# A change to a kernel

A Trainium2 kernel in Tile. Each change is traced through the code before it is run; then its result is given, and at the end why.

## The inputs

From the reference program:

~~~python
D_MODEL = 1024
BATCH = 1
SEQ = 512
DEPTH = 2
GRID_W = 64
CTX_LEN = 256
HEAD_DIM = 64
NA_HEADS = D_MODEL // 2 // HEAD_DIM
NA_WIN_ROWS = 8
NA_WIN_COLS = 16
DIFF_HEAD_DIM = 64
DIFF_V_DIM = 2 * DIFF_HEAD_DIM
DIFF_HEADS = D_MODEL // 2 // DIFF_V_DIM
NA_WIDTH = NA_HEADS * HEAD_DIM
DIFF_QK_WIDTH = DIFF_HEADS * 2 * DIFF_HEAD_DIM
DIFF_V_WIDTH = DIFF_HEADS * DIFF_V_DIM
ATTN_IN_WIDTH = 3 * NA_WIDTH + 2 * DIFF_QK_WIDTH + DIFF_V_WIDTH
ATTN_OUT_WIDTH = NA_WIDTH + DIFF_V_WIDTH
ATTN_SPLITS = [NA_WIDTH, 2 * NA_WIDTH, 3 * NA_WIDTH,
               3 * NA_WIDTH + DIFF_QK_WIDTH, 3 * NA_WIDTH + 2 * DIFF_QK_WIDTH]
CONV_WIDTH = 3
D_FF = 2816
ROPE_THETA = 10000.0
ATTN_BLOCK = 128
N_MOD = 9
N_ATTN_LAYERS = (DEPTH + 1) // 2
N_CONV_LAYERS = DEPTH // 2
EPS = 1e-6
NEG_INF = -1e30
kernel_name = "hybrid_natten_diffattn_shortconv_macaron_dit"
_drawn_inputs = setup_inputs
def setup_inputs(seed: int = 0) -> dict:
    key = jax.random.key(seed)
    ks = jax.random.split(key, 20)
    nrm = lambda k, shape, s: jax.random.normal(k, shape, jnp.float32) * s
    D = D_MODEL
    return {
        "x": nrm(ks[0], (BATCH, SEQ, D), 1.0),
        "c": nrm(ks[1], (BATCH, D), 1.0),
        "ctx": nrm(ks[2], (BATCH, CTX_LEN, D), 1.0),
        "c_ctx": nrm(ks[3], (D,), 1.0),
        "mod_w": nrm(ks[4], (DEPTH, D, N_MOD * D), D ** -0.5),
        "mod_b": nrm(ks[5], (DEPTH, N_MOD * D), 0.01),
        "norm_g": 1.0 + nrm(ks[6], (DEPTH, 3, D), 0.1),
        "ffn_w_gate": nrm(ks[7], (DEPTH, 2, D, D_FF), D ** -0.5),
        "ffn_w_up": nrm(ks[8], (DEPTH, 2, D, D_FF), D ** -0.5),
        "ffn_w_down": nrm(ks[9], (DEPTH, 2, D_FF, D), D_FF ** -0.5),
        "attn_w_in": nrm(ks[10], (N_ATTN_LAYERS, D, ATTN_IN_WIDTH), D ** -0.5),
        "attn_w_out": nrm(ks[11], (N_ATTN_LAYERS, ATTN_OUT_WIDTH, D), ATTN_OUT_WIDTH ** -0.5),
        "na_rpb": nrm(ks[12], (N_ATTN_LAYERS, NA_HEADS, 2 * NA_WIN_ROWS - 1, 2 * NA_WIN_COLS - 1), 0.2),
        "diff_lambda": nrm(ks[13], (N_ATTN_LAYERS, 4, DIFF_HEAD_DIM), 0.1),
        "diff_subln_g": 1.0 + nrm(ks[14], (N_ATTN_LAYERS, DIFF_V_DIM), 0.1),
        "conv_w_in": nrm(ks[15], (N_CONV_LAYERS, D, 3 * D), D ** -0.5),
        "conv_w_out": nrm(ks[16], (N_CONV_LAYERS, D, D), D ** -0.5),
        "conv_w": nrm(ks[17], (N_CONV_LAYERS, CONV_WIDTH, D), CONV_WIDTH ** -0.5),
        "final_g": 1.0 + nrm(ks[18], (D,), 0.1),
    }
def setup_inputs(seed=0):
    import zlib
    import numpy as np
    out = dict(_drawn_inputs(seed))
    spreads = {}
    factors = {'na_rpb': 4.622, 'diff_lambda': 8.0}
    for name, (base, spread) in spreads.items():
        noise = np.random.default_rng([zlib.crc32(name.encode()), seed]).standard_normal(out[name].shape)
        drawn = base * np.exp(spread * noise) if base else spread * noise
        out[name] = __import__('jax').numpy.asarray(drawn.astype(out[name].dtype))
    for name, factor in factors.items():
        out[name] = (out[name] * factor).astype(out[name].dtype)
    return out
~~~

## The kernel

This version passes the check below.

~~~python
import math
import numpy as np
import concourse.bass as bass
import concourse.tile as tile
from concourse import mybir
from concourse.masks import make_identity
F32 = mybir.dt.float32
F32R = mybir.dt.float32r
AF = mybir.ActivationFunctionType
ALU = mybir.AluOpType
AX = mybir.AxisListType
PSUM = bass.MemoryType.PSUM
P = 128
D = 1024
KD = D // P
N = 512
NC = 256
NT = N + NC
DFF = 2816
NF = DFF // P
ROWS = 8
GRID_W = 64
EPS = 1e-6
LAM_INIT = 0.8 - 0.6 * math.exp(-0.3 * 0)
BLOCKS = [(0, 4), (4, 4), (8, 4), (12, 6), (18, 4)]
BLOCKS0 = [(0, 6), (6, 6), (12, 6), (18, 4)]
SEG_LAT = (0, N)
SEG_CTX = (N, NT)
def build(tc, A, out):
    nc = tc.nc
    from contextlib import ExitStack
    with ExitStack() as es:
        const = es.enter_context(tc.tile_pool(name="const", bufs=1))
        sm = es.enter_context(tc.tile_pool(name="small", bufs=1))
        wp = es.enter_context(tc.tile_pool(name="w", bufs=1))
        dp = es.enter_context(tc.tile_pool(name="data", bufs=1))
        pp = es.enter_context(tc.tile_pool(name="ps", bufs=1, space=PSUM))
        dr = es.enter_context(tc.tile_pool(name="dram", bufs=1, space=bass.MemoryType.DRAM))
        cnt = [0]
        def uid(s):
            cnt[0] += 1
            return f"{s}{cnt[0]}"
        BUFS = {"xn": 16, "h": 12, "P": 4,
                "x": 12, "sc": 2, "pj": 6, "pv": 4, "P1": 4, "aux": 4}
        def dt_(tag, shape=(P, N), dtype=F32):
            return dp.tile(list(shape), dtype, tag=tag, bufs=BUFS[tag], name=uid(tag))
        def tt_(tag, shape=(P, NT), dtype=F32):
            return dp.tile(list(shape), dtype, tag=tag, bufs=BUFS[tag], name=uid(tag))
        def tmp(n):
            if n > 256:
                return dt_("pj")
            return dp.tile([P, 256], F32, tag="nh", bufs=10, name=uid("nh"))
        turn = [0]
        def acc(tag=None):
            if tag is None:
                turn[0] ^= 1
                tag = ("pj", "pv")[turn[0]]
            return pp.tile([P, N], F32, tag=tag, bufs=2, name=uid("acc"))
        def acc2(shape=(P, 2 * N)):
            return pp.tile(list(shape), F32, tag="S", bufs=2, name=uid("S"))
        def small(n, dtype=F32, bufs=1, tag=None):
            t = tag or uid("s")
            return sm.tile([P, n], dtype, tag=t, bufs=bufs, name=uid("sm"))
        wl_eng = [nc.vector]
        def load_w(src, n=1024):
            raw = wp.tile([P, 1024], F32, tag="raw", bufs=2, name=uid("raw"))
            nc.sync.dma_start(raw[:, :n], src)
            hi = wp.tile([P, 1024], F32R, tag="wh", bufs=3, name=uid("wh"))
            lo = wp.tile([P, 1024], F32R, tag="wl", bufs=3, name=uid("wl"))
            nc.scalar.activation(hi[:, :n], raw[:, :n], AF.Copy)
            wl_eng[0].tensor_tensor(lo[:, :n], raw[:, :n], hi[:, :n], op=ALU.subtract)
            return hi, lo
        def split(hi, lo, src, scale=None):
            if scale is None:
                nc.scalar.activation(hi, src, AF.Copy)
                nc.vector.tensor_tensor(lo, src, hi, op=ALU.subtract)
            else:
                nc.scalar.activation(hi, src, AF.Copy, scale=scale)
                nc.vector.scalar_tensor_tensor(lo, src, scale, hi, op0=ALU.mult, op1=ALU.subtract)
        last_mm = [None]
        def after_mm(i):
            tc.add_manual_dep(i.ins, last_mm[0].ins.name,
                              mybir.DependencyInfo(mybir.DependencyClass.NoSync, mybir.DependencyReason.DATA),
                              reason="pace")
        def mm3(outs, w, x, segs, first, last):
            (wh, wl), (xh, xl) = w, x
            for ti, (a, b) in enumerate(((wh, xh), (wh, xl), (wl, xh))):
                for o, (s0, s1) in zip(outs, segs):
                    last_mm[0] = nc.tensor.matmul(o, a, b[:, s0:s1], start=first and ti == 0, stop=last and ti == 2)
        def kslice(w, k):
            return tuple(t[:, k * P:(k + 1) * P] for t in w)
        ident = const.tile([P, P], F32, name="ident")
        make_identity(nc, ident)
        ones = const.tile([P, P], F32, name="ones")
        nc.vector.memset(ones, 1.0)
        epsb = const.tile([P, 1], F32, name="epsb")
        nc.vector.memset(epsb, EPS)
        x = [dt_("x") for _ in range(KD)]
        xc = [dt_("x") for _ in range(KD // 2)]
        XC = [xc[k // 2][:, (k % 2) * NC:(k % 2 + 1) * NC] for k in range(KD)]
        sc = {}
        def load_c(nm):
            sc[nm] = [dt_("sc" if nm == "c" else "pv") for _ in range(2)]
            for h in range(2):
                nc.sync.dma_start(sc[nm][h], A[nm][h * N:(h + 1) * N].partition_broadcast(P))
            for h in range(2):
                nc.scalar.activation(sc[nm][h], sc[nm][h], AF.Silu)
        load_c("c")
        for k in range(KD):
            nc.sync.dma_start(x[k], A["xT"][:, k, :])
        modb = const.tile([P, 144], F32, name="modb")
        nc.sync.dma_start(modb, A["modb"])
        ng = const.tile([P, 56], F32, name="ng")
        nc.sync.dma_start(ng, A["ng"])
        cw = const.tile([P, 24], F32, name="cw")
        subg = const.tile([P, 1], F32, name="subg")
        mod = {}
        def mod_col(l, m, s):
            if (l, m, s) not in mod:
                mod[l, m, s] = small(KD, tag=f"mod{l}{m}{s}")
            return mod[l, m, s]
        def mod_step(l, m, ch, dve, pool=(), paced=True, early=False):
            halves = []
            for h in range(2):
                raw = tt_("h")[:, :N] if early else dt_("aux")
                nc.sync.dma_start(raw, A["modw"][l, m, :, ch, h * N:(h + 1) * N])
                halves.append(raw)
            for s in tuple(dve) + tuple(pool):
                o = mod_col(l, m, s)
                pt = small(4, bufs=6, tag="part")
                for h, raw in enumerate(halves):
                    if s in pool:
                        pr = dt_("P1")
                        nc.gpsimd.tensor_mul(pr, raw, sc[s][h])
                    for q in range(2):
                        c = slice(q * 256, (q + 1) * 256)
                        a = pt[:, 2 * h + q:2 * h + q + 1]
                        if s in pool:
                            junk = small(256, mybir.dt.bfloat16, bufs=2, tag="junkA")
                            nc.scalar.activation(junk, pr[:, c], AF.Copy, accum_out=a)
                        else:
                            junk = small(256, mybir.dt.bfloat16, bufs=2, tag="junk")
                            i = nc.vector.scalar_tensor_tensor(junk, raw[:, c], 1.0, sc[s][h][:, c],
                                                               op0=ALU.mult, op1=ALU.mult, accum_out=a)
                            if paced:
                                after_mm(i)
                nc.vector.tensor_reduce(o[:, ch:ch + 1], pt, axis=AX.X, op=ALU.add)
                c = l * 72 + m * 8 + ch
                nc.vector.tensor_add(o[:, ch:ch + 1], o[:, ch:ch + 1], modb[:, c:c + 1])
        bg = []
        for l, m in [(0, m) for m in (2, 4, 3, 5, 7, 6, 8)] + [(1, m) for m in (1, 0, 2, 4, 3, 5, 7, 6, 8)]:
            for ch in range(KD):
                bg.append((l, m, ch, ("c",), ("c_ctx",) if l == 0 and m <= 4 else ()))
        def background(n):
            for _ in range(n):
                if bg:
                    mod_step(*bg.pop(0))
        def need(l, m):
            while any(b[0] == l and b[1] == m for b in bg):
                mod_step(*bg.pop(0))
        def mod_scale(l, m, i, s="c", out=None, ks=slice(0, KD)):
            o = small(KD, tag=uid("ms")) if out is None else out
            g = ng[:, (3 * l + i) * 8:(3 * l + i) * 8 + 8]
            nc.vector.scalar_tensor_tensor(o[:, ks], mod[l, m, s][:, ks], 1.0, g[:, ks], op0=ALU.add, op1=ALU.mult)
            return o
        def rsqrt(ps, n, width):
            y0 = tmp(n)
            nc.scalar.activation(y0[:, :n], ps, AF.Abs_reciprocal_sqrt, bias=epsb, scale=1.0 / width)
            v = tmp(n)
            nc.vector.tensor_scalar(v[:, :n], ps, -0.5 / width, -0.5 * EPS, op0=ALU.mult, op1=ALU.add)
            w = tmp(n)
            nc.scalar.activation(w[:, :n], y0[:, :n], AF.Square)
            nc.vector.tensor_mul(v[:, :n], v[:, :n], w[:, :n])
            nc.vector.scalar_tensor_tensor(y0[:, :n], v[:, :n], 1.5, y0[:, :n], op0=ALU.add, op1=ALU.mult)
            return y0[:, :n]
        class Norm:
            def __init__(self, n):
                self.n, self.ss, self.k = n, [None, None], 0
            def add(self, xk, pre=False):
                n, i = self.n, self.k // 4
                sq = tmp(n)
                nc.scalar.activation(sq[:, :n], xk, AF.Square)
                if self.ss[i] is None:
                    self.ss[i] = sq
                else:
                    (nc.gpsimd, nc.vector)[i].tensor_add(self.ss[i][:, :n], self.ss[i][:, :n], sq[:, :n])
                self.k += 1
                if pre and self.k == 5:
                    nc.scalar.activation(small(1, tag="pre"), sq[:, 0:1], AF.Abs_reciprocal_sqrt, bias=epsb, scale=0.0)
            def inv(self):
                n = self.n
                ps = acc("pv")
                for i in range(2):
                    nc.tensor.matmul(ps[:, :n], ones, self.ss[i][:, :n], start=i == 0, stop=i == 1)
                return rsqrt(ps[:, :n], n, D)
        def modulate_chunk(k, xk, y, s, b, hi, lo):
            n = xk.shape[-1]
            t = tmp(n)
            nc.vector.scalar_tensor_tensor(t[:, :n], xk, s[:, k:k + 1], y, op0=ALU.mult, op1=ALU.mult)
            if n <= 256 and k % 3 == 2:
                nc.scalar.activation(t[:, :n], t[:, :n], AF.Identity, bias=b[:, k:k + 1])
                nc.scalar.activation(hi, t[:, :n], AF.Copy)
                nc.gpsimd.tensor_tensor(lo, t[:, :n], hi, op=ALU.subtract)
                return
            nc.scalar.activation(hi, t[:, :n], AF.Identity, bias=b[:, k:k + 1])
            nc.vector.scalar_tensor_tensor(lo, t[:, :n], b[:, k:k + 1], hi, op0=ALU.add, op1=ALU.subtract)
        HALVES = [(0, 256), (256, 512)]
        def xseg(d, seg):
            return XC[d] if seg[0] >= N else x[d][:, seg[0]:seg[1]]
        class Entry:
            def __init__(self, l, i, ms, mb, segs):
                self.key, self.segs = (l, i, ms, mb), segs
                self.xn = [None] * KD
                self.norms = [Norm(s1 - s0) for s0, s1 in segs]
                self.y = [None] * len(segs)
                self.s = {}
            def stats(self, si):
                self.y[si] = self.norms[si].inv()
            def chunks(self, si, ks=range(KD)):
                l, i, ms, mb = self.key
                s0, s1 = self.segs[si]
                st = "c_ctx" if s0 >= N else "c"
                if st not in self.s:
                    need(l, ms)
                    need(l, mb)
                    self.s[st] = mod_scale(l, ms, i, st)
                for k in ks:
                    if self.xn[k] is None:
                        self.xn[k] = (tt_("xn", dtype=F32R), tt_("xn", dtype=F32R))
                    hi, lo = self.xn[k]
                    modulate_chunk(k, xseg(k, (s0, s1)), self.y[si], self.s[st], mod[l, mb, st],
                                   hi[:, s0:s1], lo[:, s0:s1])
        class Head:
            def __init__(self, units):
                self.w = [load_w(u[0]) for u in units]
                self.units = units
            def run(self, e, si, ks=range(KD)):
                seg = e.segs[si]
                for k in ks:
                    for w, (_, outs) in zip(self.w, self.units):
                        if seg in outs:
                            mm3([outs[seg]], kslice(w, k), e.xn[k], [seg], k == 0, k == KD - 1)
        def seg_outs(ps, segs):
            return {s: ps[:, s[0]:s[1]] for s in segs}
        def transition(e, down, head):
            n = len(e.segs)
            h = None
            for si in range(n):
                down(si)
                if si >= 1 and si == n - 1:
                    e.chunks(0, range(0, 4))
                e.stats(si)
            e.chunks(0, range(4, KD))
            h = head()
            h.run(e, 0)
            for si in range(1, n):
                e.chunks(si)
                h.run(e, si)
            return h
        class FFN:
            def __init__(self, fi, ctx, gates, bgn):
                self.fi, self.ctx, self.gates, self.bgn = fi, ctx, gates, bgn
                self.segs = [SEG_LAT, SEG_CTX] if ctx else [SEG_LAT]
                self.hs = {}
                self.blocks = BLOCKS if fi else BLOCKS0
            def head(self):
                fi = self.fi
                self.S = [acc2(), acc2()]
                S = self.S
                return Head([(A["wg"][fi, 0], seg_outs(S[0], HALVES)),
                             (A["wu"][fi, 0], {s: S[0][:, N + s[0]:N + s[1]] for s in HALVES}),
                             (A["wg"][fi, 1], seg_outs(S[1], HALVES))])
            def out(self, f, g, u, segs, c0, c1):
                if f not in self.hs:
                    self.hs[f] = (tt_("h", dtype=F32R), tt_("h", dtype=F32R))
                hi, lo = self.hs[f]
                sl = tt_("P")
                for gg, uu, (s0, s1) in zip(g, u, segs):
                    nc.scalar.activation(sl[:, s0:s1], gg, AF.Silu)
                    nc.vector.tensor_mul(sl[:, s0:s1], sl[:, s0:s1], uu)
                split(hi[:, c0:c1], lo[:, c0:c1], sl[:, c0:c1])
                return sl[:, c0:c1]
            def gate_up(self, e, f, segs, halves=False):
                fi = self.fi
                ws = (load_w(A["wg"][fi, f]), load_w(A["wu"][fi, f]))
                g, u = [], []
                for s in segs:
                    if s == SEG_LAT:
                        S = acc2()
                        g.append(S[:, :N])
                        u.append(S[:, N:])
                    else:
                        g.append(acc()[:, :NC])
                        u.append(acc()[:, :NC])
                for w, o in zip(ws, (g, u)):
                    for k in range(KD):
                        mm3(o, kslice(w, k), e.xn[k], segs, k == 0, k == KD - 1)
                if halves:
                    for s0, s1 in HALVES:
                        sl = self.out(f, [g[0][:, s0:s1]], [u[0][:, s0:s1]], [(s0, s1)], s0, s1)
                    if len(segs) > 1:
                        self.out(f, g[1:], u[1:], segs[1:], N, NT)
                else:
                    self.out(f, g, u, segs, segs[0][0], segs[-1][1])
                background(self.bgn)
            def after_head(self, e):
                S = self.S
                self.out(0, [S[0][:, :N]], [S[0][:, N:]], [SEG_LAT], 0, N)
                w = load_w(A["wu"][self.fi, 1])
                for k in range(KD):
                    mm3([S[1][:, N:]], kslice(w, k), e.xn[k], [SEG_LAT], k == 0, k == KD - 1)
                self.out(1, [S[1][:, :N]], [S[1][:, N:]], [SEG_LAT], 0, N)
                background(self.bgn)
            def evict(self, d, seg, ps):
                v = xseg(d, seg)
                g = self.gv[1 if seg[0] >= N else 0]
                nc.vector.scalar_tensor_tensor(v, ps, g[:, d:d + 1], v, op0=ALU.mult, op1=ALU.add)
            def down_src(self, bi, d0):
                f0, nf = self.blocks[bi]
                dpu = 8 // nf
                return A["wd"][self.fi, :, f0 * D + d0 * nf * P:f0 * D + (d0 + dpu) * nf * P], dpu * nf * P
            def down(self, bi):
                f0, nf = self.blocks[bi]
                dpu = 8 // nf
                segs = self.segs
                for d0 in range(0, KD, dpu):
                    w = load_w(*self.down_src(bi, d0))
                    for dd in range(dpu):
                        oo = [acc()[:, :s1 - s0] for s0, s1 in segs]
                        for j in range(nf):
                            mm3(oo, kslice(w, dd * nf + j), self.hs[f0 + j], segs, j == 0, j == nf - 1)
                        for o, s in zip(oo, segs):
                            self.evict(d0 + dd, s, o)
            def body(self, e, first=2):
                for bi, (f0, nf) in enumerate(self.blocks):
                    last = bi == len(self.blocks) - 1
                    for f in range(f0, f0 + nf):
                        if f >= first:
                            self.gate_up(e, f, self.segs, last and f == f0 + nf - 1)
                    if bi == 0:
                        self.gv = self.gates()
                    if not last:
                        self.down(bi)
            def tail(self, e2):
                bi = len(self.blocks) - 1
                f0, nf = self.blocks[bi]
                dpu = 8 // nf
                nu = KD // dpu
                held = {}
                def unit(u):
                    if u not in held:
                        if len(held) == 3:
                            del held[next(iter(held))]
                        held[u] = load_w(*self.down_src(bi, u * dpu))
                    return held[u]
                def down(si):
                    seg = e2.segs[si]
                    for n, u in enumerate(range(nu) if si % 2 == 0 else reversed(range(nu))):
                        w = unit(u)
                        oo = [acc()[:, :seg[1] - seg[0]] for _ in range(dpu)]
                        order = [(j, i) for i in range(dpu) for j in range(nf)]
                        if si == 0 and n == 0:
                            order = [(j, i) for j in range(nf) for i in range(dpu)]
                        for j, i in order:
                            mm3([oo[i]], kslice(w, i * nf + j), self.hs[f0 + j], [seg], j == 0, j == nf - 1)
                            if j == nf - 1:
                                d = u * dpu + i
                                self.evict(d, seg, oo[i])
                                e2.norms[si].add(xseg(d, seg), si == 0)
                return down
        def half_gate(l, m, s="c"):
            o = small(KD, tag=uid("hg"))
            nc.vector.tensor_scalar(o, mod[l, m, s], 0.5, None, op0=ALU.mult)
            return o
        def gates_fn(l, m, ctx):
            def f():
                need(l, m)
                return [half_gate(l, m)] + ([half_gate(l, m, "c_ctx")] if ctx else [])
            return f
        e = Entry(0, 0, 1, 0, [SEG_LAT, SEG_CTX])
        def stats0():
            ps = acc("pv")
            for k in range(KD):
                sq = tt_("P")[:, :N]
                nc.scalar.activation(sq, x[k], AF.Square)
                nc.tensor.matmul(ps, ones, sq, start=k == 0, stop=k == KD - 1)
            e.y[0] = rsqrt(ps, N, D)
        f0 = FFN(0, True, gates_fn(0, 2, True), 0)
        f0.S = [acc2(), acc2()]
        S = f0.S
        units = [(A["wg"][0, 0], {SEG_LAT: S[0][:, :N]}), (A["wu"][0, 0], {SEG_LAT: S[0][:, N:]}),
                 (A["wg"][0, 1], {SEG_LAT: S[1][:, :N]})]
        s0 = small(KD, tag="s0")
        e.s["c"] = s0
        h = None
        stats0()
        for ch in range(KD):
            mod_step(0, 1, ch, ("c",), paced=False, early=True)
            mod_step(0, 0, ch, (), ("c",), paced=False, early=True)
            if ch == 0:
                h = Head(units)
            mod_scale(0, 1, 0, out=s0, ks=slice(ch, ch + 1))
            e.chunks(0, [ch])
            h.run(e, 0, [ch])
        f0.after_head(e)
        load_c("c_ctx")
        for k in range(KD // 2):
            nc.sync.dma_start(xc[k], A["ctxT"][:, k, :])
        for k in range(KD):
            e.norms[1].add(XC[k])
        e.stats(1)
        nc.sync.dma_start(cw, A["convw"])
        nc.sync.dma_start(subg, A["subg"])
        for f in range(2, 6):
            f0.gate_up(e, f, [SEG_LAT])
            for ch in range((f - 2) * 2, (f - 1) * 2):
                mod_step(0, 1, ch, ("c_ctx",), paced=False)
                mod_step(0, 0, ch, (), ("c_ctx",), paced=False)
            if f >= 4:
                background(1)
        e.chunks(1)
        for f in range(6):
            f0.gate_up(e, f, [SEG_CTX])
            background(1)
        f0.bgn = 3
        f0.body(e, 6)
        e = Entry(0, 1, 4, 3, HALVES + [SEG_CTX])
        win = A["win"]
        def head0():
            f = [acc("pj"), acc("pj"), acc("pv")]
            head0.o = ([f[0]], [f[1], f[2][:, :NC]])
            return Head([(win[2, 0], seg_outs(f[0], HALVES)),
                         (win[3, 0], {**seg_outs(f[1], HALVES), SEG_CTX: f[2][:, :NC]})])
        transition(e, f0.tail(e), head0)
        xn = e.xn
        xd = [dr.tile([P, N], F32, name=uid("xd")) for _ in range(KD)]
        for k in range(KD):
            nc.sync.dma_start(xd[k], x[k])
        lamb = dt_("P1")
        nc.sync.dma_start(lamb[:, :256], A["lam"].partition_broadcast(P))
        ld = small(2)
        for i in range(2):
            junk = small(256, mybir.dt.bfloat16, bufs=2, tag="junk")
            nc.vector.scalar_tensor_tensor(junk[:, :64], lamb[:, 128 * i:128 * i + 64], 1.0,
                                           lamb[:, 128 * i + 64:128 * i + 128],
                                           op0=ALU.mult, op1=ALU.mult, accum_out=ld[:, i:i + 1])
        le = small(2)
        nc.scalar.activation(le, ld, AF.Exp)
        nlam = small(1)
        nc.vector.tensor_sub(nlam, le[:, 1:2], le[:, 0:1])
        nc.vector.tensor_scalar(nlam, nlam, -LAM_INIT, None, op0=ALU.add)
        subs = small(1)
        nc.vector.tensor_scalar(subs, subg, 1.0 - LAM_INIT, None, op0=ALU.mult)
        cosT, sinT = dt_("x"), dt_("x")
        nc.sync.dma_start(cosT, A["cos"])
        nc.sync.dma_start(sinT, A["sin"])
        TERMS = ((0, 0), (0, 1), (1, 0))
        wl_eng[0] = nc.gpsimd
        def proj_fm(src, segs, res):
            w = load_w(src)
            o = [acc("pj")[:, :s1 - s0] for s0, s1 in segs]
            for k in range(KD):
                mm3(o, kslice(w, k), xn[k], segs, k == 0, k == KD - 1)
                yield sum(s1 - s0 for s0, s1 in segs) * 3 * 0.00042
            res.extend(o)
        def proj_v(src, res):
            w = [load_w(src[:, i * 1024:(i + 1) * 1024]) for i in range(2)]
            vt = [(tt_("h", (P, 3, 256), F32R), tt_("h", (P, 3, 256), F32R)) for _ in range(2)]
            for t in range(6):
                o = acc("pj")[:, :256]
                for k in range(KD):
                    ws = [q[:, (k % 4) * 256:(k % 4 + 1) * 256] for q in w[k // 4]]
                    xs = [q[:, t * P:(t + 1) * P] for q in xn[k]]
                    for ti, (a, b) in enumerate(((xs[0], ws[0]), (xs[0], ws[1]), (xs[1], ws[0]))):
                        last_mm[0] = nc.tensor.matmul(o, a, b, start=k == 0 and ti == 0, stop=k == KD - 1 and ti == 2)
                    if k % 4 == 3:
                        yield 1.3
                hi, lo = vt[t // 3]
                split(hi[:, t % 3, :], lo[:, t % 3, :], o)
            res.extend((vt[t // 3][0][:, t % 3, :], vt[t // 3][1][:, t % 3, :]) for t in range(6))
        def rope(o, scale):
            q = dt_("pj")
            nc.scalar.activation(q, o, AF.Copy, scale=scale)
            r = dt_("pj")
            nc.vector.stream_shuffle(r, q, [i ^ 1 for i in range(32)])
            nc.vector.tensor_mul(r, r, sinT)
            nc.gpsimd.tensor_mul(q, q, cosT)
            nc.vector.tensor_add(r, r, q)
            return r
        H2 = (slice(0, 64), slice(64, P))
        Q, K, V, done = {}, {}, {}, set()
        def q_parts(q, src, dst, scale):
            qa, ql = q
            for m in range(2):
                for r in (H2[m], H2[1 - m]):
                    if scale is None:
                        nc.scalar.activation(dst(qa[m])[r], src[H2[m]], AF.Copy)
                    else:
                        nc.scalar.activation(dst(qa[m])[r], src[H2[m]], AF.Copy, scale=scale)
                if scale is None:
                    nc.vector.tensor_tensor(dst(ql)[H2[m]], src[H2[m]], dst(qa[m])[H2[m]], op=ALU.subtract)
                else:
                    nc.vector.scalar_tensor_tensor(dst(ql)[H2[m]], src[H2[m]], scale, dst(qa[m])[H2[m]],
                                                   op0=ALU.mult, op1=ALU.subtract)
        def q_out(key, o):
            q = ((dt_("pj", dtype=F32R), dt_("pj", dtype=F32R)), dt_("pj", dtype=F32R))
            if key[0] == "d":
                q_parts(q, rope(o[0], 0.125), lambda z: z, None)
            else:
                ends = lambda z: z.rearrange("p (a b) -> p a b", b=64)
                q_parts(q, ends(o[0])[:, 0:8:7, :], lambda z: ends(z[:, 0:P]), 0.125)
                q_parts(q, o[0][:, 64:448], lambda z: z[:, P:N], 0.125)
            Q[key] = q
        def k_out(key, o):
            k = (tt_("h", dtype=F32R), tt_("h", dtype=F32R))
            src = rope(o[0], 1.0) if key[0] == "d" else o[0]
            for s, (c0, c1) in ((src, SEG_LAT), (o[1], SEG_CTX)):
                for m in range(2):
                    nc.scalar.activation(k[m][H2[m], c0:c1], s[H2[m]], AF.Copy)
                    nc.vector.tensor_tensor(k[m][H2[1 - m], c0:c1], s[H2[m]], k[m][H2[m], c0:c1], op=ALU.subtract)
            K[key] = k
            done.add(key)
        def score(out, key, m, qs, ks):
            (qa, ql), k = Q[key], K[key]
            nc.tensor.matmul(out, qa[m][:, qs], ks(k[m]), start=True, stop=False)
            nc.tensor.matmul(out, ql[H2[m], qs], ks(k[m][H2[m]]), start=False, stop=True)
        def proj_qk(key):
            g = 2 if key[0] == "d" else 0
            o = []
            yield from proj_fm(win[g, key[1]], [SEG_LAT], o)
            q_out(key, o)
            o = []
            yield from proj_fm(win[g + 1, key[1]], [SEG_LAT, SEG_CTX], o)
            k_out(key, o)
        def proj_vh(kind, half):
            o = []
            yield from proj_v(A["wv"][1 if kind == "d" else 0, half], o)
            V[kind, half] = o
            done.add(("v", kind, half))
        outs = {}
        def out_proj(half):
            hl = []
            for j in range(4):
                hi, lo = tt_("xn", dtype=F32R), tt_("xn", dtype=F32R)
                split(hi[:, :N], lo[:, :N], outs[4 * half + j])
                hl.append((hi, lo))
            return hl
        need(0, 5)
        g5 = mod[0, 5, "c"]
        def out_proj_d():
            hl = out_proj(1)
            for d0 in range(0, KD, 2):
                w = load_w(A["wout"][1, d0 // 2])
                for dd in range(2):
                    d = d0 + dd
                    o = acc()
                    for j in range(4):
                        mm3([o], kslice(w, dd * 4 + j), hl[j], [SEG_LAT], j == 0, j == 3)
                        yield 0.65
                    nc.vector.scalar_tensor_tensor(x[d], o, g5[:, d:d + 1], x[d], op0=ALU.mult, op1=ALU.add)
        def reload_x():
            for k in range(KD):
                x[k] = tt_("xn")[:, :N]
                after_mm(nc.sync.dma_start(x[k], xd[k]))
            yield 0.0
        def projections():
            for half in range(2):
                if half:
                    yield from proj_qk(("d", 2))
                yield from proj_vh("d", half)
                yield from proj_qk(("d", 2 * half + 1))
            for half in range(2):
                yield from proj_qk(("n", 2 * half))
                yield from proj_vh("n", half)
                yield from proj_qk(("n", 2 * half + 1))
            yield from reload_x()
        class Diff:
            def __init__(self, h, tp):
                self.h, self.tp = h, tp
                self.needs = [("d", h)]
                self.vneeds = [("v", "d", h // 2)]
            def scores(self):
                h = self.h
                self.pd = []
                for t in (2 * self.tp, 2 * self.tp + 1):
                    st = small(10, bufs=4, tag="dst")
                    p0 = tt_("P")
                    p1 = (dt_("P1"), dt_("P1"))
                    for m in range(2):
                        S = acc2()
                        for s0, s1 in (SEG_LAT, SEG_CTX):
                            score(S[:, s0:s1], ("d", h), m, slice(t * P, (t + 1) * P), lambda z: z[:, s0:s1])
                        nc.vector.tensor_reduce(st[:, m:m + 1], S[:, :NT], axis=AX.X, op=ALU.max, negate=True)
                        if m == 0:
                            nc.scalar.activation(p0, S[:, :NT], AF.Exp, bias=st[:, 0:1], accum_out=st[:, 2:3])
                        else:
                            nc.scalar.activation(p1[0], S[:, :N], AF.Exp, bias=st[:, 1:2], accum_out=st[:, 3:4])
                            nc.scalar.activation(p1[1][:, :NC], S[:, N:NT], AF.Exp, bias=st[:, 1:2], accum_out=st[:, 4:5])
                        yield 0.98
                    nc.vector.tensor_add(st[:, 3:4], st[:, 3:4], st[:, 4:5])
                    nc.vector.reciprocal(st[:, 5:7], st[:, 2:4])
                    nc.vector.tensor_mul(st[:, 7:8], st[:, 6:7], nlam)
                    nc.vector.tensor_scalar(p0, p0, st[:, 5:6], None, op0=ALU.mult)
                    nc.vector.scalar_tensor_tensor(p0[:, :N], p1[0], st[:, 7:8], p0[:, :N], op0=ALU.mult, op1=ALU.add)
                    nc.vector.scalar_tensor_tensor(p0[:, N:], p1[1][:, :NC], st[:, 7:8], p0[:, N:],
                                                   op0=ALU.mult, op1=ALU.add)
                    self.pd.append(p0)
            def values(self):
                h, tp = self.h, self.tp
                v = V["d", h // 2]
                vs = slice((h % 2) * P, (h % 2 + 1) * P)
                o = None
                ps = []
                for c2 in range(4):
                    if c2 < 3:
                        pt = acc("pv")
                        for c in range(2):
                            for t in range(2):
                                nc.tensor.transpose(pt[:, c * 256 + t * P:c * 256 + (t + 1) * P],
                                                    self.pd[t][:, (2 * c2 + c) * P:(2 * c2 + c + 1) * P], ident)
                        p = (dt_("pv", dtype=F32R), dt_("pv", dtype=F32R))
                        split(p[0], p[1], pt)
                        ps.append(p)
                        yield 0.54
                    if c2 == 0:
                        continue
                    if o is None:
                        o = acc("pv")[:, :256]
                    c2 -= 1
                    p = ps[c2]
                    for c in range(2):
                        for ti, (a, b) in enumerate(TERMS):
                            cc = 2 * c2 + c
                            nc.tensor.matmul(o, v[cc][a][:, vs], p[b][:, c * 256:(c + 1) * 256],
                                             start=cc == 0 and ti == 0, stop=cc == 5 and ti == 2)
                    yield 0.66
                if tp == 0:
                    outs[4 + h] = dt_("x")
                r = outs[4 + h][:, tp * 256:(tp + 1) * 256]
                sq = tmp(256)
                nc.scalar.activation(sq[:, :256], o, AF.Square)
                ps = acc("pv")[:, :256]
                nc.tensor.matmul(ps, ones, sq[:, :256], start=True, stop=True)
                y = rsqrt(ps, 256, P)
                nc.vector.scalar_tensor_tensor(r, o, subs, y, op0=ALU.mult, op1=ALU.mult)
                yield 0.43
        def na_bias(h):
            b = dt_("aux")
            nc.gpsimd.memset(b, -1e30)
            wn = A["rpb"][h]
            for a in range(16):
                nc.sync.dma_start(b[a * 8:a * 8 + 8, a * 8:a * 8 + 128], wn[:, 7 * 8:23 * 8])
            for a in range(8):
                nc.sync.dma_start(b[a * 8:a * 8 + 8, 256:384], wn[:, (15 - a) * 8:(31 - a) * 8])
                nc.sync.dma_start(b[64 + a * 8:72 + a * 8, 384:512], wn[:, (7 - a) * 8:(23 - a) * 8])
            return b
        class Na:
            def __init__(self, pr, i):
                self.pr, self.i = pr, i
                self.needs = [("n", pr)]
                self.vneeds = [("v", "n", pr // 2)]
            def scores(self):
                bias = na_bias(2 * self.pr + self.i)
                self.Ps = []
                for tp in range(2):
                    S = acc2((P, 2, N))
                    st = small(8, bufs=4, tag="nst")
                    for j in range(2):
                        t = 2 * tp + j
                        if t == 0:
                            ks = lambda z: z[:, 0:N].rearrange("p (a b) -> p a b", b=P)[:, 0:4:3, :]
                        else:
                            ks = lambda z: z[:, (t - 1) * P:(t + 1) * P]
                        score(S[:, j, 0:256], ("n", self.pr), self.i, slice(t * P, (t + 1) * P), ks)
                        score(S[:, j, 256:512], ("n", self.pr), self.i, slice(t * P, (t + 1) * P), lambda z: z[:, N:NT])
                        bt = bias[:, 256:512] if t == 0 else bias[:, 0:256]
                        nc.vector.tensor_add(S[:, j, 0:256], S[:, j, 0:256], bt)
                        yield 0.65
                    nc.vector.tensor_reduce(st[:, 0:2], S, axis=AX.X, op=ALU.max, negate=True)
                    for j in range(2):
                        pm = dt_("P1") if tp == 0 else tt_("P")[:, :N]
                        nc.scalar.activation(pm, S[:, j, :], AF.Exp, bias=st[:, j:j + 1], accum_out=st[:, 2 + j:3 + j])
                        self.Ps.append(pm)
                    nc.vector.reciprocal(st[:, 4:6], st[:, 2:4])
                    for j in range(2):
                        pm = self.Ps[2 * tp + j]
                        nc.vector.tensor_scalar(pm, pm, st[:, 4 + j:5 + j], None, op0=ALU.mult)
                    yield 0.0
            def values(self):
                Ps, pr = self.Ps, self.pr
                v = V["n", pr // 2]
                vs = slice((pr % 2) * P, (pr % 2 + 1) * P)
                R = slice(self.i * 64, self.i * 64 + 64)
                o = acc("pv")
                def pv(p, c0, n, chunk, dst, first, last):
                    for ti, (a, b) in enumerate(TERMS):
                        rhs = p[b][:, c0:c0 + n]
                        if len(dst.shape) == 3:
                            rhs = rhs.rearrange("p (a b) -> p a b", b=P)
                        nc.tensor.matmul(dst, v[chunk][a][:, vs], rhs, start=first and ti == 0,
                                         stop=last and ti == 2, skip_group_check=True)
                def transposes(step):
                    pt = acc("pv")
                    dsts = []
                    if step < 2:
                        src = [Ps[t][:, 256 + step * P:256 + (step + 1) * P] for t in range(4)]
                        dsts = [(4 + step, 0, N, o)]
                    else:
                        src = []
                        for ci in range(2):
                            c = 2 * (step - 2) + ci
                            if c == 3:
                                src += [Ps[0][:, P:2 * P], Ps[3][:, P:2 * P]]
                                dst = o.rearrange("p (a b) -> p a b", b=P)[:, 0:4:3, :]
                            elif c == 0:
                                src += [Ps[0][:, 0:P], Ps[1][:, 0:P]]
                                dst = o[:, 0:256]
                            else:
                                src += [Ps[c][:, P:2 * P], Ps[c + 1][:, 0:P]]
                                dst = o[:, c * P:(c + 2) * P]
                            dsts.append((c, ci * 256, 256, dst))
                    for i, z in enumerate(src):
                        nc.tensor.transpose(pt[:, i * P:(i + 1) * P], z, ident)
                    p = (dt_("pv", dtype=F32R), dt_("pv", dtype=F32R))
                    split(p[0], p[1], pt)
                    return p, dsts
                prev = None
                for step in range(5):
                    cur = transposes(step) if step < 4 else None
                    if cur:
                        yield 0.54
                    if prev:
                        for i, (c, c0, n, dst) in enumerate(prev[1]):
                            pv(prev[0], c0, n, c, dst, c == 4, c == 3)
                        yield 0.66
                    prev = cur
                if self.i == 0:
                    outs[pr] = dt_("x")
                r = outs[pr]
                nc.scalar.activation(r[R, 64:448], o[R, P:N], AF.Copy)
                nc.scalar.activation(r[R, :].rearrange("p (a b) -> p a b", b=64)[:, 0:8:7, :],
                                     o[R, 0:P].rearrange("p (a b) -> p a b", b=64), AF.Copy)
                if pr == 3 and self.i == 0:
                    done.add("na_late")
        q_out(("d", 0), head0.o[0])
        k_out(("d", 0), head0.o[1])
        units = [Diff(h, tp) for h in range(4) for tp in range(2)] + [Na(pr, i) for pr in range(4) for i in range(2)]
        def alternate(a, b):
            gens = [g for g in (a, b) if g is not None]
            while gens:
                for g in list(gens):
                    try:
                        yield next(g)
                    except StopIteration:
                        gens.remove(g)
        def attention():
            for key in units[0].needs:
                yield key
            yield from units[0].scores()
            for i, u in enumerate(units):
                nxt = units[i + 1] if i + 1 < len(units) else None
                for key in u.vneeds + (nxt.needs if nxt else []):
                    yield key
                yield from alternate(nxt.scores() if nxt else None, u.values())
        stream = projections()
        state = {"left": 120.0, "att": 119.0}
        def advance():
            try:
                c = next(stream)
            except StopIteration:
                return False
            state["left"] -= c
            return True
        debt = 0.0
        for step in attention():
            if isinstance(step, tuple):
                while step not in done:
                    assert advance()
                continue
            ratio = max(state["left"], 0.0) / max(state["att"], 1.0)
            debt += step * ratio
            state["att"] -= step
            before = state["left"]
            while debt > 0:
                if not advance():
                    break
                debt -= before - state["left"]
                before = state["left"]
        while advance():
            pass
        wl_eng[0] = nc.vector
        for _ in out_proj_d():
            pass
        e = Entry(0, 2, 7, 6, HALVES)
        hl = out_proj(0)
        nat = lambda z, s: z.rearrange("p (c r) -> p r c", r=ROWS)[:, s[0] // 64:s[1] // 64, :]
        xold = list(x)
        for d in range(KD):
            x[d] = dt_("x")
        for d0 in range(0, KD, 2):
            w = load_w(A["wout"][0, d0 // 2])
            for dd in range(2):
                d = d0 + dd
                o = acc()
                for j in range(4):
                    mm3([o], kslice(w, dd * 4 + j), hl[j], [SEG_LAT], j == 0, j == 3)
                for si, s in enumerate(HALVES):
                    nc.vector.scalar_tensor_tensor(x[d][:, s[0]:s[1]].rearrange("p (r c) -> p r c", c=GRID_W), nat(o, s),
                                                   g5[:, d:d + 1], nat(xold[d], s), op0=ALU.mult, op1=ALU.add)
                    e.norms[si].add(x[d][:, s[0]:s[1]], si == 0)
        f1 = FFN(1, False, gates_fn(0, 8, False), 2)
        transition(e, lambda si: None, f1.head)
        f1.after_head(e)
        f1.body(e)
        e2 = Entry(1, 0, 1, 0, HALVES)
        f2 = FFN(2, False, gates_fn(1, 2, False), 2)
        transition(e2, f1.tail(e2), f2.head)
        e = e2
        f2.after_head(e)
        f2.body(e)
        e2 = Entry(1, 1, 4, 3, HALVES)
        cin = A["cin"]
        def head1():
            head1.o = [acc() for _ in range(3)]
            return Head([(cin[i, 0], seg_outs(o, HALVES)) for i, o in zip((1, 2, 0), head1.o)])
        transition(e2, f2.tail(e2), head1)
        e = e2
        zs = []
        for d in range(KD):
            o = head1.o
            if d:
                o = []
                for i in (1, 2, 0):
                    ps = acc()
                    w = load_w(cin[i, d])
                    for k in range(KD):
                        mm3([ps], kslice(w, k), e.xn[k], [SEG_LAT], k == 0, k == KD - 1)
                    o.append(ps)
            cs = dt_("pj")
            nc.scalar.activation(cs, o[0], AF.Copy)
            nc.vector.tensor_mul(cs, cs, o[1])
            v = dt_("pj")
            nc.vector.tensor_scalar(v, cs, cw[:, 8 + d:9 + d], None, op0=ALU.mult)
            nc.vector.scalar_tensor_tensor(v[:, 1:], cs[:, :N - 1], cw[:, d:d + 1], v[:, 1:], op0=ALU.mult, op1=ALU.add)
            nc.vector.scalar_tensor_tensor(v[:, :N - 1], cs[:, 1:], cw[:, 16 + d:17 + d], v[:, :N - 1],
                                           op0=ALU.mult, op1=ALU.add)
            nc.vector.tensor_mul(v, v, o[2])
            z = tuple(tt_("h", dtype=F32R)[:, :N] if d < 6 else dt_("x", dtype=F32R) for _ in range(2))
            split(z[0], z[1], v)
            zs.append(z)
            background(1)
        need(1, 5)
        g5 = mod[1, 5, "c"]
        e2 = Entry(1, 2, 7, 6, HALVES)
        for d in range(KD):
            w = load_w(A["cout"][d])
            o = acc()
            for k in range(KD):
                mm3([o], kslice(w, k), zs[k], [SEG_LAT], k == 0, k == KD - 1)
            for si, s in enumerate(HALVES):
                v = xseg(d, s)
                nc.vector.scalar_tensor_tensor(v, o[:, s[0]:s[1]], g5[:, d:d + 1], v, op0=ALU.mult, op1=ALU.add)
                e2.norms[si].add(v, si == 0)
        f3 = FFN(3, False, gates_fn(1, 8, False), 0)
        transition(e2, lambda si: None, f3.head)
        e = e2
        f3.after_head(e)
        f3.body(e)
        e2 = Entry(1, 2, 7, 6, HALVES)
        down = f3.tail(e2)
        for si, (s0, s1) in enumerate(HALVES):
            down(si)
            e2.stats(si)
            for k in range(KD):
                o = tmp(256)
                nc.vector.scalar_tensor_tensor(o, x[k][:, s0:s1], ng[:, 48 + k:49 + k], e2.y[si], op0=ALU.mult, op1=ALU.mult)
                nc.sync.dma_start(out[:, k, s0:s1], o)
def _layout(inputs):
    f = {k: np.asarray(v) for k, v in inputs.items()}
    c_ = np.ascontiguousarray
    A = {}
    tok = np.arange(N).reshape(ROWS, GRID_W).T.reshape(-1)
    fm = lambda z: z.T.reshape(KD, P, -1).transpose(1, 0, 2)
    A["xT"] = c_(fm(f["x"][0][tok]))
    A["ctxT"] = c_(fm(f["ctx"][0]).reshape(P, KD // 2, 2 * NC))
    A["c"] = c_(f["c"].reshape(D))
    A["c_ctx"] = c_(f["c_ctx"].reshape(D))
    A["modw"] = c_(f["mod_w"].reshape(2, D, 9, KD, P).transpose(0, 2, 4, 3, 1))
    A["modb"] = c_(f["mod_b"].reshape(2 * 9 * KD, P).T)
    A["ng"] = c_(np.concatenate([f["norm_g"].reshape(6 * KD, P), f["final_g"].reshape(KD, P)]).T)
    A["convw"] = c_(f["conv_w"].reshape(3 * KD, P).T)
    A["subg"] = c_(f["diff_subln_g"].reshape(P, 1))
    A["lam"] = c_(f["diff_lambda"].reshape(256))
    def up(w):
        s = w.shape
        z = w.reshape(*s[:-2], KD, P, s[-1] // P, P)
        z = np.moveaxis(z, -2, -4)
        z = np.swapaxes(z, -3, -2)
        return z.reshape(*s[:-2], s[-1] // P, P, D)
    A["wg"] = c_(up(f["ffn_w_gate"].reshape(4, D, DFF)))
    A["wu"] = c_(up(f["ffn_w_up"].reshape(4, D, DFF)))
    wd = f["ffn_w_down"].reshape(4, NF, P, KD, P)
    A["wd"] = c_(np.stack([np.concatenate([wd[i, f0:f0 + nf].transpose(1, 2, 0, 3).reshape(P, -1) for f0, nf in bl], axis=-1)
                           for i, bl in enumerate([BLOCKS0, BLOCKS, BLOCKS, BLOCKS])]))
    wi = f["attn_w_in"][0]
    cols = [wi[:, i * 512:(i + 1) * 512] for i in range(6)]
    A["win"] = c_(np.stack([up(cols[i]) for i in (0, 1, 3, 4)]))
    v = np.stack([cols[2], cols[5]]).reshape(2, KD, P, 2, 256)
    A["wv"] = c_(v.transpose(0, 3, 2, 1, 4).reshape(2, 2, P, 2048))
    wo = f["attn_w_out"][0].reshape(2, 4, P, 4, 2, P)
    A["wout"] = c_(wo.transpose(0, 3, 2, 4, 1, 5).reshape(2, 4, P, D))
    A["cin"] = c_(up(f["conv_w_in"][0]).reshape(3, KD, P, D))
    A["cout"] = c_(up(f["conv_w_out"][0]))
    rpb = f["na_rpb"][0]
    rows = np.arange(8)[None, :] - np.arange(8)[:, None] + 7
    A["rpb"] = c_(rpb[:, rows, :].transpose(0, 1, 3, 2).reshape(8, 8, 248))
    inv = np.float32(10000.0) ** (-np.arange(16, dtype=np.float32) / np.float32(16))
    row = (tok // GRID_W).astype(np.float32)
    col = (tok % GRID_W).astype(np.float32)
    ang = np.concatenate([row[:, None] * inv, col[:, None] * inv], axis=-1)
    pi = (np.arange(P) % 64) // 2
    sgn = np.where(np.arange(P) % 2 == 0, -1.0, 1.0).astype(np.float32)
    A["cos"] = c_(np.cos(ang).astype(np.float32).T[pi])
    A["sin"] = c_(np.sin(ang).astype(np.float32).T[pi] * sgn[:, None])
    return A
def kernel(**inputs):
    import concourse.bacc as bacc
    from concourse.bass_utils import run_bass_kernel_spmd
    arrays = _layout(inputs)
    nc = bacc.Bacc("TRN2", target_bir_lowering=False, num_devices=1)
    A = {n: nc.dram_tensor(n, a.shape, mybir.dt.from_np(a.dtype), kind="ExternalInput").ap() for n, a in arrays.items()}
    out = nc.dram_tensor("out", (P, KD, N), F32, kind="ExternalOutput").ap()
    with tile.TileContext(nc) as tc:
        build(tc, A, out)
    r = run_bass_kernel_spmd(nc, [arrays], core_ids=[0])
    o = r.results[0]["out"]
    return np.ascontiguousarray(np.asarray(o).transpose(2, 1, 0).reshape(1, N, D))
~~~

## The check

Each version is built for the chip and then run in the instruction-level simulator with its race detector on. The run must end, and the outputs must be finite and agree with the reference within bounds. A version can fail by a data race, a semaphore race, a deadlock, NaN or inf, wrong values, a read of memory that it has not written, or a refusal by the build. The simulator fills memory that was never written with NaN and refuses most reads of bytes that still belong to an earlier tile. Tile gives a tile its slot at its first write; tiles of one tag take their slots in the order in which the code first writes them, while other ready work may be reordered; a deadlock over slots is found when the kernel is built.

## Change 1, to the kernel above

~~~diff
--- before.py
+++ after.py
@@ -24,6 +24,7 @@
 LAM_INIT = 0.8 - 0.6 * math.exp(-0.3 * 0)
 BLOCKS = [(0, 4), (4, 4), (8, 4), (12, 6), (18, 4)]
 BLOCKS0 = [(0, 6), (6, 6), (12, 6), (18, 4)]
+CH, RK = 2, 4
 SEG_LAT = (0, N)
 SEG_CTX = (N, NT)
 def build(tc, A, out):
@@ -244,15 +245,23 @@
             return {s: ps[:, s[0]:s[1]] for s in segs}
         def transition(e, down, head):
             n = len(e.segs)
-            h = None
+            ready = [(0, k) for k in range(KD)]
+            def chunks(m):
+                for _ in range(m):
+                    if ready:
+                        si, k = ready.pop(0)
+                        e.chunks(si, [k])
             for si in range(n):
-                down(si)
-                if si >= 1 and si == n - 1:
-                    e.chunks(0, range(0, 4))
-                e.stats(si)
-            e.chunks(0, range(4, KD))
+                for i, _ in enumerate(down(si)):
+                    if si == n - 1 and n > 1:
+                        chunks(CH)
+                if si < n - 1:
+                    e.stats(si)
+            chunks(KD)
             h = head()
-            h.run(e, 0)
+            h.run(e, 0, range(0, RK))
+            e.stats(n - 1)
+            h.run(e, 0, range(RK, KD))
             for si in range(1, n):
                 e.chunks(si)
                 h.run(e, si)
@@ -367,6 +376,7 @@
                                 d = u * dpu + i
                                 self.evict(d, seg, oo[i])
                                 e2.norms[si].add(xseg(d, seg), si == 0)
+                        yield
                 return down
         def half_gate(l, m, s="c"):
             o = small(KD, tag=uid("hg"))
@@ -809,7 +819,7 @@
                                                    g5[:, d:d + 1], nat(xold[d], s), op0=ALU.mult, op1=ALU.add)
                     e.norms[si].add(x[d][:, s[0]:s[1]], si == 0)
         f1 = FFN(1, False, gates_fn(0, 8, False), 2)
-        transition(e, lambda si: None, f1.head)
+        transition(e, lambda si: (), f1.head)
         f1.after_head(e)
         f1.body(e)
         e2 = Entry(1, 0, 1, 0, HALVES)
@@ -821,7 +831,7 @@
         e2 = Entry(1, 1, 4, 3, HALVES)
         cin = A["cin"]
         def head1():
-            head1.o = [acc() for _ in range(3)]
+            head1.o = [acc(t) for t in ('pj', 'pj', 'pv')]
             return Head([(cin[i, 0], seg_outs(o, HALVES)) for i, o in zip((1, 2, 0), head1.o)])
         transition(e2, f2.tail(e2), head1)
         e = e2
@@ -862,14 +872,15 @@
                 nc.vector.scalar_tensor_tensor(v, o[:, s[0]:s[1]], g5[:, d:d + 1], v, op0=ALU.mult, op1=ALU.add)
                 e2.norms[si].add(v, si == 0)
         f3 = FFN(3, False, gates_fn(1, 8, False), 0)
-        transition(e2, lambda si: None, f3.head)
+        transition(e2, lambda si: (), f3.head)
         e = e2
         f3.after_head(e)
         f3.body(e)
         e2 = Entry(1, 2, 7, 6, HALVES)
         down = f3.tail(e2)
         for si, (s0, s1) in enumerate(HALVES):
-            down(si)
+            for _ in down(si):
+                pass
             e2.stats(si)
             for k in range(KD):
                 o = tmp(256)
~~~

### Trace

1. Hunks in order.
   - `CH, RK = 2, 4`: two module constants.
   - `transition`: chunks of segment 0 are issued two at a time after each unit of the last `down`. `e.stats(n - 1)` moves behind the head's first four k. This touches data tags `nh` (10) and `xn` (16) and PSUM tag `pv` (2).
   - `tail`: `yield` turns `down` into a generator.
   - The f1 and f3 calls: the lambda returns `()`.
   - `head1`: PSUM tags are fixed as `pj`, `pj`, `pv`.
   - The last loop drains `down(si)` with `for`/`pass`.

2. Is any generator left unconsumed, so that its evictions never happen? The tail's `down` goes to `transition` for f0, f1 and f2, which enumerates it to the end, and to the last loop, which iterates it. `self.down(bi)` in `body` is the separate FFN method and holds no yield. `enumerate(())` makes no trips and raises nothing. The yield stands inside `for n, u`, after the `for j, i` loop, so each unit is evicted and added to the norm before control leaves. The loop resumes with the same `held`. `CH` and `RK` are not rebound in `build`. This closes.

3. Trips for n = 2, with nf = 4, dpu = 2, nu = 4.
   - si = 0: four units run and no chunks are issued, since 0 is not n - 1. Then `e.stats(0)` sets y[0].
   - si = 1: after units 3, 2, 1, 0 come chunk pairs (0,1), (2,3), (4,5), (6,7). `ready` is then empty, and `chunks(KD)` does nothing.
   - Head, run k = 0..3, `e.stats(1)`, run k = 4..7, `e.chunks(1)`, run segment 1.

   Each `e.chunks(0,[k])` reads y[0], which `e.stats(0)` has set. `e.chunks(1)` reads y[1], set by the moved stats.
   For n = 3, stats(0) and stats(1) precede `down(2)`, chunks of segment 0 fall in `down(2)`, and stats(2) comes before `e.chunks(2)`.
   For the empty lambda, the norms were filled before the call. stats(0), then eight chunks in `chunks(KD)`, then the head, then stats(1) follow. No None is used as an operand.

4. Does an early chunk read x before its final value? In `down(1)` the eviction is of `x[d][:, 256:512]`, while the chunk reads `x[k][:, 0:256]`, finished by `down(0)`. With n = 3 the last eviction is of `XC[d]`, in other tiles. No chunk needs a residual still to come.

5. The first chunk pair takes `xn` slots while the tail is under way. The old entry holds 16 `xn` tiles. Their last readers are the `gate_up` matmuls of the last block, all written before `tail`; the tail's matmuls read `hs` and weights only. In the f1 transition the other `xn` tiles are `xold` and `hl`, whose readers also come before the call. The new tiles wait only on earlier instructions, so no slot cycle arises.

6. Tag `nh`, ten slots. Norm squares, chunk temporaries and `rsqrt` all draw on it. In the worst case, n = 3 during `down(2)`, the long-lived tiles are y[0], y[1], ss[0] and ss[1]: four. Each further square or `t` is released by its own readers, which need no later `nh` tile. At stats(2) the three tiles y0, v and w bring the held count to 7 of 10. The two sums stay alive longer, up to the moved stats, but between them and it only transient `t` tiles are taken. With n = 2 the held count is one less. This closes below the limit.

7. PSUM, where moving stats behind the head could lock. `inv` takes `acc("pv")` with two slots.
   - FFN heads use tag `S` twice, four banks, so `pv` holds only drained accumulators.
   - `head0` has f[0] and f[1] in `pj`. f[2] in `pv` is first written by the SEG_CTX run, after stats(2), and gets its slot then.
   - `head1` now has `pj`, `pj`, `pv`. All three are open after k = 3. One `pv` slot is taken and the second is free for the statistics matmul.

   With the alternating `acc()`, a start on `pv` would have given pv, pj, pv and left no slot, so the fixed tags matter. The total is unchanged: 2 + 2 + 4 = 8 banks.

8. Does the fixed choice upset the later `acc()` sequence? `turn` is not toggled by the three named calls, so d = 1 may start with either tag. The d = 0 accumulators are read by `activation(cs, o[0])`, `tensor_mul(cs, cs, o[1])` and `tensor_mul(v, v, o[2])`, written before the d = 1 matmuls. Any three alternating accumulators need at most two of one tag. No one-generation demand exceeds its slots.

9. Is an accumulation group damaged by splitting the run? `mm3` gets `k == 0` and `k == KD - 1` from absolute k, so start occurs once in range(0,4) and stop once in range(4,8). The Trainium skill's PSUM page says a first matmul clears the has-written bits of its whole bank on the quadrants written. The `ones` matmul goes to a `pv` slot other than the head's, so it clears none of the head's bits. Segment 1 of the same bank starts only after segment 0 has stopped at k = 7, as MATMULs run in program order. The sums are kept.

10. Written order on PE: k = 0..3, the `ones` matmuls, k = 4..7. The `ones` matmuls wait for the adds on GpSimd and VectorE of the last segment. Those adds depend on evictions whose matmuls precede the head. Chunks 4..7 of segment 0 also come before it. Nothing waits on k = 4..7 in order to release `ones`.

11. `need` now fires inside `down`. It writes `aux`, `part` and `junk` tiles, none of them `raw`, `wh` or `wl`. For the f0 tail, 2 + 6 + 16·3 = 56 background steps were already taken, which equals 7·8 steps of layer 0, so `need` issues nothing. For later tails the steps are layer 1 with no pool part, so `sc["c_ctx"]` is not read. `after_mm` ties each to `last_mm[0]`, an earlier matmul, so the pace edges only point backwards.

12. Weight slots: the tail keeps at most three in `held`, and chunks load none. The head's loads wait for tail units whose matmuls are already written. The moved stats load nothing. The order of loads is the same as before.

13. Operands: the chunk and stats instructions keep their engines and memories. The GpSimd subtraction for k % 3 == 2 works on SBUF tiles only, and no instruction form is new. SBUF tags do not grow.

14. Weighing: the riskiest new access is the statistics accumulator in `pv` while `head1` is open. It closes by `head1.o = [acc(t) for t in ('pj', 'pj', 'pv')]`, which leaves one of two slots. Groups, slots, data order and arithmetic all close, so the forecast is that this version passes.

Verdict before the run: it passes the check (chance of passing: 94 in 100).

### Result

The version passed the check.

## Why change 1 passed

A near version deadlocked:

~~~text
DeadlockException: Deadlock detected!
Tile acc3534_16934 (needed by I-16935, InstMatmult from kernel.py::195) is waiting for a slot of tag 'pv' of pool 'ps' (bufs=2); all of that tag's slots are held by acc3522_16877, acc3524_16879.
Tile wh3552_17102 (needed by I-17104, InstActivation from kernel.py::71) is waiting for a slot of tag 'wh' of pool 'w' (bufs=3); all of that tag's slots are held by wh3526_16882, wh3529_16888, wh3532_16894.
Tile raw3559_17162 (needed by I-17163, InstDMACopy from kernel.py::68) is waiting for a slot of tag 'raw' of pool 'w' (bufs=2); all of that tag's slots are held by raw3551_17100, raw3555_17131.
[cut]
~~~

From that version to this one:

~~~diff
--- before.py
+++ after.py
@@ -832,5 +832,5 @@
         cin = A["cin"]
         def head1():
-            head1.o = [acc() for _ in range(3)]
+            head1.o = [acc(t) for t in ('pj', 'pj', 'pv')]
             return Head([(cin[i, 0], seg_outs(o, HALVES)) for i, o in zip((1, 2, 0), head1.o)])
         transition(e2, f2.tail(e2), head1)
~~~

The easiest place to break is the `head1` transition. `h.run(e, 0, range(0, RK))` opens three accumulators, and `e.stats(n - 1)` then asks for another through `ps = acc("pv")`. None of the three can be released before `h.run(e, 0, range(RK, KD))`, the segment 1 run and the reads at d = 0, all written later.

Tag `pv` has two slots. `head1.o = [acc(t) for t in ('pj', 'pj', 'pv')]` holds one, so the `ones` matmul takes the other. `rsqrt` drains it, and the chunks of segment 1 get their `y`.

The near version differs only in `head1.o = [acc() for _ in range(3)]`. Its message shows both `pv` slots held by acc3522 and acc3524, while acc3534, needed by an InstMatmult, waits. The numbering fits pv, pj, pv, then nine names for the head's three weight loads, with the statistics accumulator behind them. Line 195, which the message names for the waiting matmul, is the `ones` matmul in `inv`. The waits on `wh` and `raw` fit weight loads queued behind the stalled head.

The rule comes from the code and the message: tiles of a tag take slots in written order, and a tile on which a holder's last reader depends cannot wait for that holder. FFN heads use tag `S`, and `head0` writes its `pv` tile only after `stats(2)`.

On a chip. No chip run of this version is shown, and a pass in the simulator leaves that open.

The trace in hindsight. The forecast was right. Step 7 decided it: it counted one `pv` slot for `head1` and named pv, pj, pv as the failing order, which the near version's message confirms.

Step 11 is false in "For later tails the steps are layer 1". After `f1`, 21 calls of `background(2)` have taken 42 of the 72 layer 1 steps, and its tail needs only the first 16. After `f2` the list is empty. So `need` issues nothing in any tail. The conclusion stands.

The recounts of 56 steps and eight banks hold. Seven of ten `nh` slots in step 6 is only an upper bound, because the last reader of y[0], chunk 7 of segment 0, is written before stats(2). The result settles the slot doubts of steps 5, 6 and 12.

To carry over. When a statistics matmul is moved between the two parts of a split accumulation, count the PSUM slots of its tag that the open accumulators hold, and follow an alternating tag choice to its actual start.
